# A change to a kernel

A Trainium2 kernel in raw Bass. Each change is traced through the code before it is run; then its result is given, and at the end why.

## The inputs

From the reference program:

~~~python
D_MODEL = 1024
BATCH = 1
SEQ = 512
DEPTH = 1
CHUNK = 64
MEM_LEN = 256
EPS = 1e-6
S5_WIDTH = D_MODEL // 2
S5_GROUP_DIM = 16
S5_GROUPS = S5_WIDTH // S5_GROUP_DIM
S5_STATE = 64
SGU_WIDTH = D_MODEL // 2
SGU_GROUPS = 4
SGU_GROUP_DIM = SGU_WIDTH // SGU_GROUPS
SGU_BLOCK = 2 * CHUNK
XA_HEADS = 4
XA_HEAD_DIM = 128
XA_WIDTH = XA_HEADS * XA_HEAD_DIM
N_BRANCHES = 3
D_FF = -(-8 * D_MODEL // (3 * 256)) * 256
SPLITS = (S5_WIDTH, S5_WIDTH + SGU_WIDTH, S5_WIDTH + 2 * SGU_WIDTH,
          S5_WIDTH + 2 * SGU_WIDTH + XA_WIDTH)
IN_WIDTH = S5_WIDTH + 2 * SGU_WIDTH + XA_WIDTH + N_BRANCHES * D_MODEL
kernel_name = "hybrid_s5_gmlp_memxattn_block"
~~~

The reference program's inputs, by name, type and shape:

~~~text
x: float32 [1, 512, 1024]
mem: float32 [1, 256, 1024]
g_mix: float32 [1, 1024]
w_in: float32 [1, 1024, 5120]
b_gate: float32 [1, 3072]
a_re: float32 [1, 32, 64]
a_im: float32 [1, 32, 64]
log_dt: float32 [1, 32]
bm_re: float32 [1, 32, 64, 16]
bm_im: float32 [1, 32, 64, 16]
cm_re: float32 [1, 32, 16, 64]
cm_im: float32 [1, 32, 16, 64]
d_skip: float32 [1, 512]
w_glu: float32 [1, 512, 512]
b_glu: float32 [1, 512]
g_sgu: float32 [1, 512]
beta_sgu: float32 [1, 512]
w_s: float32 [1, 4, 128, 128]
b_s: float32 [1, 4, 128]
g_mem: float32 [1, 1024]
w_kv: float32 [1, 1024, 1024]
w_a_out: float32 [1, 512, 1024]
w_b_out: float32 [1, 512, 1024]
w_c_out: float32 [1, 512, 1024]
w_out: float32 [1, 1024, 1024]
g_ffn: float32 [1, 1024]
w_gate: float32 [1, 1024, 2816]
w_up: float32 [1, 1024, 2816]
w_down: float32 [1, 2816, 1024]
g_final: float32 [1024]
~~~

## The kernel

This version passes the check below. Parts that the changes do not touch are left out, as marked.

~~~python
from contextlib import ExitStack
import concourse.bass as bass
import numpy as np
from concourse import mybir
P = 128
D = 1024
T = 512
M = 256
KD = D // P
WB = 512
KB = WB // P
FF = 2816
KF = FF // P
HEADS = 4
EPS = 1e-6
SCALE = 128.0 ** -0.5
TILE = 1024
BLOCKS = 16
ROUND = 4
ROUNDS = BLOCKS // ROUND
L = 4
NC = T // L
CH = 32
T_ZA, T_ZV = 0, 4
T_QK = 8
T_VU = 16
T_J1 = 24
T_J2 = T_J1 + 6 * 4
T_GLU = T_J2 + 2
T_WO = T_J2 + 14
T_FF = T_WO + KD
T_DN = T_FF + 4 * (KF // 2)
TILES = T_DN + KF
WARM_UP = 24
RAW = 2
NS = 2
C_GMIX, C_GMEM, C_GFFN, C_GFIN = 0, 8, 16, 24
C_BGATE = 32
C_BGLU = C_BGATE + 24
C_ID = C_BGLU + 4
C_ARE = C_ID + P
C_AIM, C_LDT = C_ARE + 16, C_ARE + 32
PADDED = BLOCKS + ROUND
C_BRE = C_ARE + 48
C_BIM = C_BRE + 16 * PADDED
C_CRE = C_BIM + 16 * PADDED
C_CIM = C_CRE + 256
C_D = C_CIM + 256
N_SMALL = C_D + 16
TWO_PI = 2 * np.pi
ROUNDER = 12582912.0
PI_HI = 6.28125
PI_MID = float(np.float32(round((TWO_PI - PI_HI) * 2 ** 20) / 2 ** 20))
PI_LO = float(np.float32(TWO_PI - PI_HI - PI_MID))
HALF_PI = float(np.float32(np.pi / 2))
SIN_MAX = 3.1415925
def build(nc, xt_d, mem_d, small_d, sgu_d, w_d, out_d):
    F = mybir.dt.float32
    R = mybir.dt.float32r
    ACT = mybir.ActivationFunctionType
    ALU = mybir.AluOpType
    AX = mybir.AxisListType.X
    ds = bass.ds
    with ExitStack() as ctx:
        def sem(name):
            return ctx.enter_context(nc.semaphore(name))
        base = (nc.sbuf_base + 63) // 64 * 64
        def at(name, off, shape, dt=F):
            return nc.alloc_sbuf_tensor_at(name, shape, dt, offset=off)
        o_raw = base
        o_hi = o_raw + RAW * 4096
        o_lo = o_hi + NS * 4096
        o_x = o_lo + NS * 4096
        o_h = o_x + 16384
        o_a = o_h + 32768
        o_b = o_a + 16384
        o_c = o_b + 32768
        o_u = o_c + 32768
        o_e = o_u + 8192
        o_f = o_e + 16384
        o_g = o_f + 8192
        o_s = o_g + 6144
        o_d = o_s + (N_SMALL * 4 + 63) // 64 * 64
        raw = at("raw", o_raw, [P, RAW, TILE])
        w_hi = at("w_hi", o_hi, [P, NS, TILE], R)
        w_lo = at("w_lo", o_lo, [P, NS, TILE], R)
        xT = at("xT", o_x, [P, KD, T])
        h_hi = at("h_hi", o_h, [P, KD, T], R)
        h_lo = at("h_lo", o_h + 16384, [P, KD, T], R)
        osq = at("osq", o_h, [P, KD, T])
        osum = at("osum", o_h + 16384, [P, 2, T])
        spread = at("spread", o_h + 20480, [P, 4, P])
        last_hi = at("last_hi", o_h + 22528, [P, TILE], R)
        last_lo = at("last_lo", o_h + 26624, [P, TILE], R)
        memf = at("memf", o_a, [P, KD, M])
        qT = at("qT", o_a, [P, HEADS, T])
        kT = at("kT", o_a + 8192, [P, HEADS, M])
        vM = at("vM", o_a + 12288, [P, 2, WB])
        mgf = at("mgf", o_a, [P, KD, T])
        vtok = at("vtok", o_b, [P, 4, WB])
        ug = at("ug", o_b + 8192, [P, KB, T])
        sgu = at("sgu", o_b + 16384, [P, 4, WB])
        prob = at("prob", o_b + 24576, [P, 8, M])
        bb_tmp = at("bb_tmp", o_b + 24576, [P, 4, BLOCKS, 16])
        ba = [at(f"ba{i}", o_b + 2048 * i, [P, ROUND, L, CH]) for i in range(2)]
        gt = [at(f"gt{i}", o_b + 4096 + 2048 * i, [P, ROUND, P]) for i in range(2)]
        ca = [at(f"ca{i}", o_b + 8192 + 4096 * i, [P, ROUND, L + 1, CH]) for i in range(2)]
        toep = at("toep", o_b + 16384, [P, ROUND, P])
        uc = at("uc", o_b + 18432, [P, ROUND, NC])
        rot = [at(f"rot{i}", o_b + 20480 + 2048 * i, [P, ROUND, NC]) for i in range(4)]
        st = [at(f"st{i}", o_b + 28672 + 2048 * i, [P, ROUND, NC]) for i in range(2)]
        ya_hi = at("ya_hi", o_b, [P, KB, T], R)
        ya_lo = at("ya_lo", o_b + 8192, [P, KB, T], R)
        y2f = at("y2f", o_b + 16384, [P, 2, T])
        mg_hi = at("mg_hi", o_b, [P, KD, T], R)
        mg_lo = at("mg_lo", o_b + 16384, [P, KD, T], R)
        m_hi = at("m_hi", o_c, [P, KD, M], R)
        m_lo = at("m_lo", o_c + 8192, [P, KD, M], R)
        yb_hi = at("yb_hi", o_c, [P, KB, T], R)
        yb_lo = at("yb_lo", o_c + 8192, [P, KB, T], R)
        y2_hi = at("y2_hi", o_c, [P, KB, T], R)
        y2_lo = at("y2_lo", o_c + 8192, [P, KB, T], R)
        tab_tmp = at("tab_tmp", o_c + 16384, [P, 4, BLOCKS, NC // 2])
        o_hiT = at("o_hiT", o_c + 16384, [P, HEADS, T], R)
        o_loT = at("o_loT", o_c + 24576, [P, HEADS, T], R)
        uT = at("uT", o_u, [P, KB, T])
        act_hi = at("act_hi", o_a, [P, KF, T], R)
        act_lo = at("act_lo", o_a + KF * T * 4, [P, KF, T], R)
        assert o_a + 2 * KF * T * 4 == o_e
        cosT = at("cosT", o_e, [P, BLOCKS, NC])
        sinT = at("sinT", o_e + 8192, [P, BLOCKS, NC])
        silu = at("silu", o_e, [P, 2, T])
        actf = at("actf", o_e + 4096, [P, 2, T])
        zg = at("zg", o_e, [P, 4, T])
        std = at("std", o_e + 10240, [P, T])
        mstd = at("mstd", o_f, [P, M])
        mrstd = at("mrstd", o_f + 1024, [P, M])
        pT = at("pT", o_f, [P, 2, 2, T])
        yaf = at("yaf", o_f, [P, KB, T])
        mf = at("mf", o_f, [P, 2, T])
        sq = at("sq", o_g, [P, 2, T])
        sqsum = at("sqsum", o_g + 4096, [P, T])
        th = at("th", o_g, [P, 2, T])
        prod = at("prod", o_g + 4096, [P, T])
        small = at("small", o_s, [P, N_SMALL])
        s5p = at("s5p", o_d, [P, 20, PADDED])
        o_d2 = o_d + 1600
        ones = at("ones", o_d2, [P, P])
        rstd = at("rstd", o_d2 + 512, [P, T])
        o_d3 = o_d2 + 2560
        (eps, hbias, stats, mv, vrs, vstd, smx, snm, ssum, srec, tstd, trstd, mtstd, mtrstd) = (
            at(n, o_d3 + 128 * i, shape) for i, (n, shape) in enumerate((
                ("eps", [P, 1]), ("hbias", [P, 28]), ("stats", [P, 4, 6]), ("mv", [P, 4, 2]), ("vrs", [P, 4]),
                ("vstd", [P, 4]), ("smx", [P, 16]), ("snm", [P, 16]), ("ssum", [P, 16]), ("srec", [P, 16]),
                ("tstd", [P, 4]), ("trstd", [P, 4]), ("mtstd", [P, 2]), ("mtrstd", [P, 2]))))
        assert o_d3 + 128 * 14 <= nc.sbuf_usable_end, o_d3 + 128 * 14 - nc.sbuf_usable_end
        bank = [ctx.enter_context(nc.psum_tensor(f"bank{i}", [P, T], F)) for i in range(8)]
        ident = small[:, C_ID:C_ID + P]
        def fv(t):
            return t.bitcast(F)
        def flat(ap):
            return ap.rearrange("p a b -> p (a b)")
        def sems(names):
            return [sem(n) for n in names.split()]
        raw_loaded = [sem(f"raw_loaded{i}") for i in range(RAW)]
        w_rounded, w_ready, w_half = sems("w_rounded w_ready w_half")
        w_used = sem("w_used")
        x_loaded = [sem(f"x_loaded{i}") for i in range(4)]
        vec_loaded, small_loaded, mem_loaded, sgu_loaded = sems("vec_loaded small_loaded mem_loaded sgu_loaded")
        consts, wst_masked = sems("consts wst_masked")
        dve_step = sem("dve_step")
        norms = {n: dict(zip(("sq", "sum", "ssq", "std", "hi", "lo"),
                             sems(" ".join(f"{n}_{k}" for k in ("sq", "sum", "ssq", "std", "hi", "lo")))))
                 for n in ("x", "m", "f")}
        tok_ssq, tok_std, rstd_ready, mrstd_ready = sems("tok_ssq tok_std rstd_ready mrstd_ready")
        za_taken, zv_taken, zq_taken, k_taken, v_taken, zu_scaled, zu_ready = sems(
            "za_taken zv_taken zq_taken k_taken v_taken zu_scaled zu_ready")
        var_ready, vstd_ready, vln_ready = sems("var_ready vstd_ready vln_ready")
        sgu_done, sgu_taken, yb_f, yb_hi_s, yb_lo_s = sems("sgu_done sgu_taken yb_f yb_hi_s yb_lo_s")
        sc_done, mx_ready, exp_done, p_ready = sems("sc_done mx_ready exp_done p_ready")
        pt_done, pt_act, pt_dve, pv_done, o_hi_s, o_lo_s = sems("pt_done pt_act pt_dve pv_done o_hi_s o_lo_s")
        dt_ready, ang_ready, trig_ready = sems("dt_ready ang_ready trig_ready")
        j1_g, j1_th, j1_merge = sems("j1_g j1_th j1_merge")
        uc_ready, bc_ready, gt_done, gt_ready, vin_done, st_ready, y_done, y_taken = sems(
            "uc_ready bc_ready gt_done gt_ready vin_done st_ready y_done y_taken")
        ya_hi_s, ya_lo_s, glu_th, y2_f, y2_hi_s, y2_lo_s = sems("ya_hi_s ya_lo_s glu_th y2_f y2_hi_s y2_lo_s")
        j2_g, j2_th, j2_prod, j2_m, j2_hi, j2_lo = sems("j2_g j2_th j2_prod j2_m j2_hi j2_lo")
        x1_ready = sem("x1_ready")
        ff_g, ff_u, ff_silu, ff_act, ff_hi, ff_lo = sems("ff_g ff_u ff_silu ff_act ff_hi ff_lo")
        dn_part, part_taken = sems("dn_part part_taken")
        dn_done, x2_ready, x2_sq, sum_dve, sum_pool, xg_ready = sems(
            "dn_done x2_ready x2_sq sum_dve sum_pool xg_ready")
        o_ssq, o_std, diag_ready, o_wide, o_rstd = sems("o_ssq o_std diag_ready o_wide o_rstd")
        out_dve, out_pool, out_stored = sems("out_dve out_pool out_stored")
        OUT_DVE, OUT_POOL = range(0, 6), range(6, KD)
        HALF = T // 2
        HALVES = (slice(0, HALF), slice(HALF, T))
        def before(eng, *sems):
            for x in sems:
                eng.drain().then_inc(x, 1)
        SCORE_BANK, PT_BANK = (0, 2, 0, 0), (2, 2, 0, 2)
        SGU_BANK = (6, 7, 0, 1)
        J2_TILE = [T_J2 + t for t in (0, 1, 4, 5, 8, 9, 10, 11)]
        J2_OUT = [T_J2 + t for t in (6, 7, 12, 13)]
        WIDE_BANKS = ((1, 2), (3, 4))
        Y_BANK, G_BANK = (2, 3, 6, 7), (0, 1, 4, 5)
        class Steps:
            def __init__(self, eng, s):
                self.eng, self.s, self.base, self.n = eng, s, 0, 0
            def go(self, ins):
                ins.then_inc(self.s, 1)
                self.n += 1
            def wait(self):
                self.eng.wait_ge(self.s, self.base + self.n)
            def link(self, ins):
                self.go(ins)
                self.wait()
            def enter(self, i, per):
                self.outer, self.per = self.base + self.n, per
                self.base, self.n = self.base + self.n + i * per, 0
            def leave(self, count):
                assert self.n == self.per, self.n
                self.base, self.n = self.outer + count * self.per, 0
        block = ctx.enter_context(nc.Block())
        @block.sync
        def _(sp):
            def load_weights(s, t, tile):
                sp.dma_start(raw[:, s, :], tile).then_inc(raw_loaded[s], 16)
            def load_x(i):
                sp.dma_start(xT[:, 2 * i:2 * i + 2, :], xt_d[:, 2 * i:2 * i + 2, :]).then_inc(x_loaded[i], 16)
            sp.dma_start(small[:, 0:C_ARE], small_d[:, 0:C_ARE]).then_inc(vec_loaded, 16)
            load_x(0)
            load_weights(0, 0, w_d[0, :, :])
            load_x(1)
            load_x(2)
            load_x(3)
            load_weights(1, 1, w_d[1, :, :])
            def next_weights(t):
                sp.wait_ge(w_ready, t + 1 - RAW)
                load_weights(t % RAW, t, w_d[t, :, :])
            next_weights(2)
            sp.dma_start(memf[:, :, :], mem_d).then_inc(mem_loaded, 16)
            next_weights(3)
            sp.dma_start(small[:, C_ARE:N_SMALL], small_d[:, C_ARE:N_SMALL]).then_inc(small_loaded, 16)
            next_weights(4)
            sp.dma_start(sgu[:, :, :], sgu_d).then_inc(sgu_loaded, 16)
            next_weights(5)
            with nc.sync.Fori(3, TILES // RAW) as i:
                for s in range(RAW):
                    sp.wait_ge(w_ready, i * RAW + (s + 1 - RAW))
                    load_weights(s, i * RAW + s, w_d[ds(i * RAW + s, 1), :, :].rearrange("a p n -> p (a n)"))
            for h, tokens in enumerate(HALVES):
                for k in (0, 1, 6, 2, 3, 7, 4, 5):
                    if k in OUT_DVE:
                        sp.wait_ge(out_dve, len(OUT_DVE) * h + k + 1)
                    else:
                        sp.wait_ge(out_pool, len(OUT_POOL) * h + k - OUT_POOL[0] + 1)
                    sp.dma_start(out_d[k, :, tokens], xT[:, k, tokens]).then_inc(out_stored, 16)
            sp.wait_ge(out_stored, 2 * 16 * KD)
        @block.gpsimd
        def _(pool):
            nc.gpsimd.memset(ones[:, :], 1.0)
            nc.gpsimd.memset(eps[:, :], EPS).then_inc(consts, 1)
            def low_weights(s, t):
                pool.wait_ge(w_rounded, t + 1)
                nc.gpsimd.tensor_tensor(w_lo[:, s, :], raw[:, s, :], fv(w_hi[:, s, :]),
                                        ALU.subtract).then_inc(w_ready, 1)
            def low_weights_in_halves(s, t):
                pool.wait_ge(w_rounded, t + 1)
                for j, done in enumerate((w_half, w_ready)):
                    c = slice(j * TILE // 2, (j + 1) * TILE // 2)
                    nc.gpsimd.tensor_tensor(w_lo[:, s, c], raw[:, s, c], fv(w_hi[:, s, c]),
                                            ALU.subtract).then_inc(done, 1)
            for t in range(NS):
                low_weights_in_halves(t, t)
            with nc.gpsimd.Fori(1, T_QK // NS) as i:
                for s in range(NS):
                    low_weights(s, i * NS + s)
            pool.wait_ge(sgu_loaded, 16)
            wst = sgu[:, 3, :].rearrange("p (g t) -> p g t", g=4)
            nc.gpsimd.affine_select(out=wst, in_=wst, pattern=[[0, 4], [1, P]], compare_op=ALU.is_ge,
                                    fill=0.0, base=0, channel_multiplier=-1).then_inc(wst_masked, 1)
            with nc.gpsimd.Fori(T_QK // NS, T_J1 // NS) as i:
                for s in range(NS):
                    low_weights_in_halves(s, i * NS + s)
            with nc.gpsimd.Fori(T_J1 // NS, TILES // NS - 1) as i:
                for s in range(NS):
                    low_weights(s, i * NS + s)
            low_weights(0, TILES - 2)
            pool.wait_ge(w_rounded, TILES)
            nc.gpsimd.tensor_tensor(last_lo[:, :], raw[:, 1, :], fv(last_hi[:, :]), ALU.subtract).then_inc(w_ready, 1)
            def sum_odd(h, tokens):
                pool.wait_ge(x2_sq, KD * h + 4)
                nc.gpsimd.tensor_tensor(osum[:, 1, tokens], osq[:, 1, tokens], osq[:, 3, tokens], ALU.add
                                        ).then_inc(sum_pool, 1)
                pool.wait_ge(x2_sq, KD * h + 6)
                pool.wait_ge(sum_pool, 2 * h + 1)
                nc.gpsimd.tensor_tensor(osum[:, 1, tokens], osum[:, 1, tokens], osq[:, 5, tokens], ALU.add
                                        ).then_inc(sum_pool, 1)
            def scale_out(h, tokens):
                pool.wait_ge(o_rstd, h + 1)
                for k in OUT_POOL:
                    pool.wait_ge(xg_ready, len(OUT_POOL) * h + k - OUT_POOL[0] + 1)
                    nc.gpsimd.tensor_tensor(xT[:, k, tokens], xT[:, k, tokens], rstd[:, tokens], ALU.mult
                                            ).then_inc(out_pool, 1)
            for step in (sum_odd, scale_out):
                for h, tokens in enumerate(HALVES):
                    step(h, tokens)
        @block.scalar
        def _(act):
            def round_weights(t, m=0, per=0):
                slot = t % NS
                act.wait_ge(raw_loaded[slot], 16 * (per // 2) * m + 16 * (t // 2 + 1))
                if t >= NS:
                    act.wait_ge(w_used, per * m + (t + 1 - NS))
                nc.scalar.activation(w_hi[:, slot, :], raw[:, slot, :], ACT.Copy).then_inc(w_rounded, 1)
            def square(s, src, k, width):
                if k >= 2:
                    act.wait_ge(s["sum"], k - 1)
                nc.scalar.activation(sq[:, k % 2, 0:width], src, ACT.Square).then_inc(s["sq"], 1)
            def root(out, src):
                return nc.scalar.activation(out, src, ACT.Sqrt, bias=eps[:, 0:1], scale=1.0 / D)
            def round_tile(s, dst, src, gain, k):
                nc.scalar.activation(dst[:, k, :], src[:, k, :], ACT.Copy,
                                     scale=small[:, gain + k:gain + k + 1]).then_inc(s["hi"], 1)
            act.wait_ge(consts, 1)
            nc.scalar.activation(tstd[:, 0:1], ones[:, 0:1], ACT.Copy)
            act.wait_ge(vec_loaded, 16)
            for k in range(KD):
                if k % 2 == 0:
# ... lines 331 to 334 left out
            for k in range(KD):
                square(norms["x"], xT[:, k, :], k, T)
                if k == 3:
                    round_weights(T_ZA + 2)
            act.wait_ge(mem_loaded, 16)
            for k in range(KD):
                round_tile(norms["m"], m_hi, memf, C_GMEM, k)
# ... lines 342 to 348 left out
            act.wait_ge(tok_ssq, 1)
            root(tstd[:, :], bank[6][:, 0:4]).then_inc(tok_std, 1)
            round_weights(T_ZV)
            act.wait_ge(norms["m"]["ssq"], 1)
# ... lines 353 to 355 left out
            round_weights(T_ZV + 1)
            act.wait_ge(small_loaded, 16)
            nc.scalar.activation(s5p[:, 0, 0:16], small[:, C_LDT:C_LDT + 16], ACT.Exp).then_inc(dt_ready, 1)
            round_weights(T_ZV + 2)
# ... lines 360 to 368 left out
            for c in range(4):
                nc.scalar.activation(vtok[:, c, :], bank[4 + c][:, :], ACT.Gelu_apprx_tanh,
                                     scale=trstd[:, c:c + 1]).then_inc(zv_taken, 1)
            for t in range(2, 6):
                round_weights(T_QK + t)
            act.wait_ge(var_ready, 4)
            nc.scalar.activation(vstd[:, :], mv[:, :, 1], ACT.Sqrt, bias=eps[:, 0:1]).then_inc(vstd_ready, 1)
            for t in range(6, 10):
                round_weights(T_QK + t)
            def softmax_exp(h):
                for tt in range(4):
                    act.wait_ge(mx_ready, 2 * h + tt // 2 + 1)
                    if h >= 2:
                        act.wait_ge(pt_done, h - 1)
                    i = 4 * h + tt
                    b = SCORE_BANK[h] + tt // 2
                    nc.scalar.activation(prob[:, i % 8, :], bank[b][:, (tt % 2) * M:(tt % 2 + 1) * M], ACT.Exp,
                                         bias=snm[:, i:i + 1], scale=SCALE, accum_out=ssum[:, i:i + 1]
                                         ).then_inc(exp_done, 1)
            def gelu_u(c):
                act.wait_ge(zu_scaled, c + 1)
                nc.scalar.activation(ug[:, c, :], ug[:, c, :], ACT.Gelu_apprx_tanh).then_inc(zu_ready, 1)
            def take_pt(h):
                act.wait_ge(pt_done, h + 1)
                if h >= 2:
                    act.wait_ge(pv_done, h - 1)
                nc.scalar.activation(pT[:, h % 2, 0, :], bank[PT_BANK[h]][:, :], ACT.Copy).then_inc(pt_act, 1)
            def round_o(h):
                act.wait_ge(pv_done, h + 1)
                nc.scalar.activation(o_hiT[:, h, :], bank[4 + h % 2][:, :], ACT.Copy).then_inc(o_hi_s, 1)
            def round_yb(g):
                act.wait_ge(yb_f, g + 1)
                nc.scalar.activation(yb_hi[:, g, :], ug[:, g, :], ACT.Copy).then_inc(yb_hi_s, 1)
            softmax_exp(0)
            softmax_exp(1)
# ... lines 404 to 430 left out
            def half_tanh(buf, src, bias):
                return nc.scalar.activation(buf, src, ACT.Tanh, bias=bias, scale=0.5)
            def gate(n, m, done, col):
                act.wait_ge(j1_g, 4 * m + (done + 1))
                half_tanh(th[:, n, :], th[:, n, :], hbias[:, ds(2 * m + (col + n), 1)]).then_inc(j1_th, 1)
            with nc.scalar.Fori(0, ROUNDS) as m:
                for n in range(2):
                    round_weights(T_J1 + 2 + n, m, 6)
# ... lines 439 to 441 left out
                for q in range(ROUND):
                    for j in range(L):
                        src = uT[32 * q:32 * q + 32, ds(m, 1), :].rearrange("p a (c j) -> p (a c) j", j=L)
                        ins = nc.scalar.activation(uc[32 * j:32 * j + 32, q, :], src[:, :, j], ACT.Copy)
                ins.then_inc(uc_ready, 1)
                for j in range(4, 7):
# ... lines 448 to 460 left out
            for c in range(KB):
                nc.scalar.activation(ya_hi[:, c, :], yaf[:, c, :], ACT.Copy).then_inc(ya_hi_s, 1)
            def gate0(g):
                act.wait_ge(j2_g, g + 1)
                half_tanh(zg[:, g % 4, :], zg[:, g % 4, :], hbias[:, g:g + 1]).then_inc(j2_th, 1)
            def round_merged(g):
                act.wait_ge(j2_m, g + 1)
                nc.scalar.activation(mg_hi[:, g, :], mf[:, g % 2, :], ACT.Copy).then_inc(j2_hi, 1)
            for n in range(2):
                round_weights(T_J2 + 2 + n)
                gate0(n)
            for t in range(2):
# ... lines 473 to 478 left out
                for c in (2 * t, 2 * t + 1):
                    act.wait_ge(y2_f, c + 1)
                    nc.scalar.activation(y2_hi[:, c, :], y2f[:, c % 2, :], ACT.Copy).then_inc(y2_hi_s, 1)
            for n in range(2):
                round_weights(T_J2 + 6 + n)
                gate0(2 + n)
            for g in (0, 2):
                round_weights(T_J2 + 8 + g // 2)
                round_merged(g)
                round_merged(g + 1)
            for n in range(4):
                round_weights(T_J2 + 10 + n)
                gate0(4 + n)
            for g in (4, 6):
                round_weights(T_WO + g // 2 - 2)
                round_merged(g)
                round_merged(g + 1)
            s = norms["f"]
            for k in range(KD):
                round_weights(T_WO + k + 2)
                act.wait_ge(x1_ready, k + 5)
                round_tile(s, h_hi, xT, C_GFFN, k)
                act.wait_ge(s["sum"], max(k, 1))
                nc.scalar.activation(sq[:, k % 2, :], xT[:, k, :], ACT.Square).then_inc(s["sq"], 1)
            round_weights(T_FF + 2)
            act.wait_ge(s["ssq"], 1)
            root(std[:, :], bank[4][:, :]).then_inc(s["std"], 1)
            with nc.scalar.Fori(0, KF // 2) as i:
                def round_hidden(n):
                    act.wait_ge(ff_act, 2 * i + (n + 1))
                    nc.scalar.activation(act_hi[:, ds(2 * i + n, 1), :], actf[:, n:n + 1, :], ACT.Copy
                                         ).then_inc(ff_hi, 1)
                round_weights(T_FF + 3, i, 4)
                round_weights(T_FF + 4, i, 4)
                for n in range(2):
                    act.wait_ge(ff_g, 2 * i + (n + 2))
                    nc.scalar.activation(silu[:, n, :], silu[:, n, :], ACT.Silu).then_inc(ff_silu, 1)
                round_hidden(0)
                round_weights(T_FF + 5, i, 4)
                round_hidden(1)
                round_weights(T_FF + 6, i, 4)
            with nc.scalar.Fori(0, KF // 2 - 2) as i:
                for j in range(2):
                    round_weights(T_DN + 3 + j, i, 2)
            act.wait_ge(raw_loaded[1], 16 * (TILES // 2))
            nc.scalar.activation(last_hi[:, :], raw[:, 1, :], ACT.Copy).then_inc(w_rounded, 1)
            def square_x2(h, k):
                act.wait_ge(x2_ready, KD * h + k + 1)
                nc.scalar.activation(osq[:, k, HALVES[h]], xT[:, k, HALVES[h]], ACT.Square).then_inc(x2_sq, 1)
            def times_gain(h):
                for k in OUT_POOL:
                    act.wait_ge(x2_sq, KD * h + k + 1)
                    nc.scalar.activation(xT[:, k, HALVES[h]], xT[:, k, HALVES[h]], ACT.Copy,
                                         scale=small[:, C_GFIN + k:C_GFIN + k + 1]).then_inc(xg_ready, 1)
            def last_root(h):
                act.wait_ge(o_ssq, h + 1)
                root(tstd[:, 2 * h:2 * h + 2], bank[0][:, 0:2]).then_inc(o_std, 1)
            def take_wide(h):
                act.wait_ge(o_wide, 2 * h + 2)
                nc.scalar.activation(rstd[:, HALVES[h]], bank[WIDE_BANKS[h][1]][:, 0:HALF], ACT.Copy
                                     ).then_inc(o_rstd, 1)
            for k in range(KD):
                square_x2(0, k)
            times_gain(0)
            for k in range(KD):
                square_x2(1, k)
                if k == 3:
                    last_root(0)
            times_gain(1)
            take_wide(0)
            last_root(1)
            take_wide(1)
        @block.vector
        def _(dve):
            V = nc.vector
            steps = Steps(dve, dve_step)
            go, link = steps.go, steps.link
            def tt(out, a, b, op):
                return V.tensor_tensor(out, a, b, op)
            def add_square(s, k, width, value):
                dve.wait_ge(s["sq"], value)
                if k == 0:
                    V.tensor_copy(sqsum[:, 0:width], sq[:, 0, 0:width]).then_inc(s["sum"], 1)
                else:
                    dve.wait_ge(s["sum"], k)
                    tt(sqsum[:, 0:width], sqsum[:, 0:width], sq[:, k % 2, 0:width], ALU.add).then_inc(s["sum"], 1)
            def low_tile(s, hi, lo, src, gain, k):
                dve.wait_ge(s["hi"], k + 1)
                V.scalar_tensor_tensor(lo[:, k, :], src[:, k, :], small[:, gain + k:gain + k + 1], fv(hi[:, k, :]),
                                       ALU.mult, ALU.subtract).then_inc(s["lo"], 1)
            dve.wait_ge(vec_loaded, 16)
            for k in range(KD):
                if k % 2 == 0:
                    dve.wait_ge(x_loaded[k // 2], 16)
                low_tile(norms["x"], h_hi, h_lo, xT, C_GMIX, k)
            for k in range(KD):
                add_square(norms["x"], k, T, k + 1)
            dve.wait_ge(mem_loaded, 16)
            for k in range(KD):
                low_tile(norms["m"], m_hi, m_lo, memf, C_GMEM, k)
# ... lines 579 to 584 left out
            dve.wait_ge(tok_std, 1)
            V.reciprocal(trstd[:, :], tstd[:, :]).then_inc(rstd_ready, 1)
            for c in range(3):
                dve.wait_ge(w_used, T_ZA + c + 1)
# ... lines 589 to 597 left out
            are, aim = small[:, C_ARE:C_ARE + 16], small[:, C_AIM:C_AIM + 16]
            dve.wait_ge(small_loaded, 16)
            go(V.memset(s5p[:, 8:10, BLOCKS:PADDED], 0.0))
            dve.wait_ge(dt_ready, 1)
            go(tt(XR, are, DT, ALU.mult))
            link(tt(TH, aim, DT, ALU.mult))
            link(V.tensor_scalar(T0, TH, 1.0 / TWO_PI, ROUNDER, ALU.mult, ALU.add))
            link(V.tensor_scalar(T1, T0, ROUNDER, None, ALU.subtract))
            link(V.scalar_tensor_tensor(T0, T1, -PI_HI, TH, ALU.mult, ALU.add))
            link(V.scalar_tensor_tensor(T2, T1, -PI_MID, T0, ALU.mult, ALU.add))
            link(V.scalar_tensor_tensor(T0, T1, -PI_LO, T2, ALU.mult, ALU.add))
            link(V.tensor_scalar(RR, T0, SIN_MAX, -SIN_MAX, ALU.min, ALU.max))
            link(V.tensor_scalar(T1, RR, -1.0, None, ALU.mult))
            link(tt(T2, T1, RR, ALU.max))
            V.tensor_scalar(RC, T2, -1.0, HALF_PI, ALU.mult, ALU.add).then_inc(ang_ready, 1)
# ... lines 613 to 617 left out
            steps.wait()
            go(V.tensor_scalar(T2, ARE, -1.0, None, ALU.add))
            link(tt(T3, T0, T1, ALU.add))
            link(V.reciprocal(T4, T3))
# ... lines 622 to 628 left out
            steps.wait()
            link(tt(T3, T0, T1, ALU.subtract))
            link(tt(FIM, T3, T4, ALU.mult))
            def wide(v, n):
                return v.unsqueeze(2).to_broadcast([P, BLOCKS, n])
# ... lines 634 to 639 left out
            steps.wait()
            go(tt(bre, bb_tmp[:, 0, :, :], bb_tmp[:, 1, :, :], ALU.subtract))
            go(tt(bim, bb_tmp[:, 2, :, :], bb_tmp[:, 3, :, :], ALU.add))
            cim = small[:, C_CIM:C_CIM + 256]
            link(V.tensor_scalar(cim, cim, -1.0, None, ALU.mult))
            link(tt(T0, MAG, MAG, ALU.mult))
            link(tt(M4, T0, T0, ALU.mult))
            def turn_squared(re, im, rs, is_):
                go(tt(T0, rs, rs, ALU.mult))
                go(tt(T1, is_, is_, ALU.mult))
                go(V.scalar_tensor_tensor(T2, rs, 2.0, is_, ALU.mult, ALU.mult))
                steps.wait()
                go(tt(re, T0, T1, ALU.subtract))
                link(V.tensor_copy(im, T2))
            turn_squared(ER, EI, CS, SN)
# ... lines 655 to 658 left out
            while n < NC:
# ... lines 660 to 664 left out
                steps.wait()
                go(tt(cosT[:, :, n:2 * n], q[0], q[1], ALU.subtract))
                link(tt(sinT[:, :, n:2 * n], q[2], q[3], ALU.add))
                n *= 2
# ... lines 669 to 675 left out
            link(V.reciprocal(vrs[:, :], vstd[:, :]))
            dve.wait_ge(sgu_loaded, 16)
            for c in range(4):
                link(V.tensor_scalar(vtok[:, c, :], vtok[:, c, :], mv[:, c, 0:1], vrs[:, c:c + 1],
                                     ALU.subtract, ALU.mult))
                link(tt(vtok[:, c, :], vtok[:, c, :], sgu[:, 0, :], ALU.mult))
                tt(vtok[:, c, :], vtok[:, c, :], sgu[:, 1, :], ALU.add).then_inc(vln_ready, 1)
# ... lines 683 to 688 left out
            def head_max(h):
                for half in range(2):
                    i = 4 * h + 2 * half
                    dve.wait_ge(sc_done, 2 * h + half + 1)
                    b = SCORE_BANK[h] + half
                    link(V.tensor_reduce(smx[:, i:i + 2], bank[b][:, :].rearrange("p (a m) -> p a m", m=M),
                                         AX, ALU.max))
                    V.tensor_scalar(snm[:, i:i + 2], smx[:, i:i + 2], -SCALE, None, ALU.mult
                                    ).then_inc(mx_ready, 1)
            def head_scale(h):
                dve.wait_ge(exp_done, 4 * h + 4)
                link(V.reciprocal(srec[:, 4 * h:4 * h + 4], ssum[:, 4 * h:4 * h + 4]))
                for t4 in range(4):
                    i = 4 * h + t4
                    V.tensor_scalar(prob[:, i % 8, :], prob[:, i % 8, :], srec[:, i:i + 1], None, ALU.mult
                                    ).then_inc(p_ready, 1)
            def take_pt(h):
                dve.wait_ge(pt_done, h + 1)
                if h >= 2:
                    dve.wait_ge(pv_done, h - 1)
                V.tensor_copy(pT[:, h % 2, 1, :], bank[PT_BANK[h] + 1][:, :]).then_inc(pt_dve, 1)
            def low_o(h):
                dve.wait_ge(o_hi_s, h + 1)
                tt(o_loT[:, h, :], bank[4 + h % 2][:, :], fv(o_hiT[:, h, :]), ALU.subtract).then_inc(o_lo_s, 1)
            def scale_u(c):
                dve.wait_ge(w_used, T_VU + 2 * c + 2)
                tt(ug[:, c, :], bank[6 + c % 2][:, :], rstd[:, :], ALU.mult).then_inc(zu_scaled, 1)
            def gated(g):
                dve.wait_ge(sgu_done, g + 1)
                b = SGU_BANK[g]
                bias = sgu[:, 2, g * P:(g + 1) * P].unsqueeze(1).to_broadcast([P, 4, P])
                tt(prod[:, :].rearrange("p (b t) -> p b t", b=4), bank[b][:, :].rearrange("p (b t) -> p b t", b=4),
                   bias, ALU.add).then_inc(sgu_taken, 1)
                dve.wait_ge(sgu_taken, g + 1)
                dve.wait_ge(zu_ready, g + 1)
                tt(ug[:, g, :], prod[:, :], ug[:, g, :], ALU.mult).then_inc(yb_f, 1)
                dve.wait_ge(yb_f, g + 1)
            def low_yb(g):
                dve.wait_ge(yb_hi_s, g + 1)
                tt(yb_lo[:, g, :], ug[:, g, :], fv(yb_hi[:, g, :]), ALU.subtract).then_inc(yb_lo_s, 1)
            head_max(0)
            head_max(1)
# ... lines 731 to 741 left out
            for c in range(2):
                V.tensor_scalar(vM[:, c, :], bank[4 + c][:, :], mtrstd[:, c:c + 1], None, ALU.mult
                                ).then_inc(v_taken, 1)
            scale_u(3)
# ... lines 746 to 765 left out
            def b_powers(b0):
# ... lines 767 to 773 left out
                for j in range(L - 2, -1, -1):
# ... lines 775 to 778 left out
                    steps.wait()
                    go(tt(ba[0][:, :, j, :], q[0], q[1], ALU.subtract))
                    link(tt(ba[1][:, :, j, :], q[2], q[3], ALU.add))
            def decay_of(b0):
                return (*(s5p[:, i, :][:, ds(b0, 4)].unsqueeze(2).to_broadcast([P, ROUND, CH]) for i in (8, 9)),
                        [rot[j][:, :, 0:CH] for j in range(4)])
            b_powers(0)
            def blk(v, m):
                return v[:, ds(4 * m, 4)]
            with nc.vector.Fori(0, ROUNDS) as m:
                steps.enter(m, 75)
                dve.wait_ge(y_done, m + 1)
# ... lines 791 to 797 left out
                for j in range(1, L + 1):
# ... lines 799 to 803 left out
                    go(tt(ca[0][:, :, j, :], q[0], q[1], ALU.add))
                    ins = tt(ca[1][:, :, j, :], q[2], q[3], ALU.subtract)
                    if j < L:
                        link(ins)
                    else:
                        ins.then_inc(bc_ready, 1)
                def scale_gate(n, idx):
                    dve.wait_ge(w_used, 6 * m + (T_J1 + (0, 1, 3, 4)[idx] + 1))
                    dve.wait_ge(j1_merge, 4 * m + (1 if idx < 2 else idx))
                    tt(th[:, n, :], bank[n][:, :], rstd[:, :], ALU.mult).then_inc(j1_g, 1)
                scale_gate(0, 0)
                scale_gate(1, 1)
                def merge(first, n):
                    val = 4 * m + ((0 if first else 2) + n + 1)
                    dve.wait_ge(w_used, 6 * m + (T_J1 + (3 if first else 6)))
                    dve.wait_ge(j1_th, val)
                    dst = mgf[:, ds(2 * m + n, 1), :].rearrange("p a t -> p (a t)")
                    if first:
                        V.scalar_tensor_tensor(dst, th[:, n, :], 1.0, bank[2 + n][:, :], ALU.add, ALU.mult
                                               ).then_inc(j1_merge, 1)
                    else:
                        V.scalar_tensor_tensor(prod[:, :], th[:, n, :], 1.0, bank[2 + n][:, :], ALU.add,
                                               ALU.mult).then_inc(j1_merge, 1)
# ... lines 827 to 878 left out
            def scale_gate0(g):
                dve.wait_ge(w_used, J2_TILE[g] + 1)
                if g >= 4:
                    dve.wait_ge(j2_prod, g - 3)
                tt(zg[:, g % 4, :], bank[G_BANK[g % 4]][:, :], rstd[:, :], ALU.mult).then_inc(j2_g, 1)
            def merge0(g):
                dve.wait_ge(w_used, J2_OUT[g // 2] + 1)
                dve.wait_ge(j2_th, g + 1)
                if g:
                    dve.wait_ge(j2_m, g)
                V.scalar_tensor_tensor(prod[:, :], zg[:, g % 4, :], 1.0, bank[Y_BANK[g % 4]][:, :],
                                       ALU.add, ALU.mult).then_inc(j2_prod, 1)
                dve.wait_ge(j2_prod, g + 1)
                if g >= 2:
                    dve.wait_ge(j2_lo, g - 1)
                V.scalar_tensor_tensor(mf[:, g % 2, :], prod[:, :], 0.5, mgf[:, g, :], ALU.mult, ALU.add
                                       ).then_inc(j2_m, 1)
            def low_merged(g):
                dve.wait_ge(j2_hi, g + 1)
                tt(mg_lo[:, g, :], mf[:, g % 2, :], fv(mg_hi[:, g, :]), ALU.subtract).then_inc(j2_lo, 1)
            scale_gate0(0)
            for c in range(KB):
                dve.wait_ge(ya_hi_s, c + 1)
                tt(ya_lo[:, c, :], yaf[:, c, :], fv(ya_hi[:, c, :]), ALU.subtract).then_inc(ya_lo_s, 1)
            scale_gate0(1)
            for t in range(2):
# ... lines 905 to 910 left out
                for c in (2 * t, 2 * t + 1):
                    dve.wait_ge(y2_hi_s, c + 1)
                    tt(y2_lo[:, c, :], y2f[:, c % 2, :], fv(y2_hi[:, c, :]), ALU.subtract).then_inc(y2_lo_s, 1)
            dve.wait_ge(y2_lo_s, KB)
            for h4 in (0, 4):
# ... lines 916 to 927 left out
            with nc.vector.Fori(0, 2) as i:
                for c in range(4):
# ... lines 930 to 934 left out
                    V.scalar_tensor_tensor(h_lo[:, ds(4 * i + c, 1), :].rearrange("p a t -> p (a t)"), xi,
                                           small[:, ds(4 * i + (C_GFFN + c), 1)],
                                           fv(h_hi[:, ds(4 * i + c, 1), :]).rearrange("p a t -> p (a t)"),
                                           ALU.mult, ALU.subtract).then_inc(s["lo"], 1)
                    dve.wait_ge(s["sq"], 4 * i + (c + 1))
                    dve.wait_ge(s["sum"], 4 * i + (c + 1))
# ... lines 941 to 946 left out
            with nc.vector.Fori(0, KF // 2) as i:
# ... lines 948 to 957 left out
                for n in range(2):
                    dve.wait_ge(ff_hi, 2 * i + (n + 1))
                    tt(act_lo[:, ds(2 * i + n, 1), :], actf[:, n:n + 1, :], fv(act_hi[:, ds(2 * i + n, 1), :]),
                       ALU.subtract).then_inc(ff_lo, 1)
            def add_x1(h, k):
                tokens = HALVES[h]
                dve.wait_ge(dn_done, KD * h + k + 1)
                tt(xT[:, k, tokens], bank[k][:, tokens], xT[:, k, tokens], ALU.add).then_inc(x2_ready, 1)
                if k in (3, 5, 7):
                    dve.wait_ge(x2_sq, KD * h + k)
                    if k > 3:
                        dve.wait_ge(sum_dve, 3 * h + k // 2 - 1)
                    tt(osum[:, 0, tokens], osq[:, 0, tokens] if k == 3 else osum[:, 0, tokens],
                       osq[:, k - 1, tokens], ALU.add).then_inc(sum_dve, 1)
            def spread_root(h):
                dve.wait_ge(o_std, h + 1)
                c = slice(2 * h, 2 * h + 2)
                link(V.reciprocal(trstd[:, c], tstd[:, c]))
                tt(spread[:, c, :], ident.unsqueeze(1).to_broadcast([P, 2, P]),
                   trstd[:, c].unsqueeze(2).to_broadcast([P, 2, P]), ALU.mult).then_inc(diag_ready, 1)
            def scale_out(h, tiles):
                dve.wait_ge(o_wide, 2 * h + 1)
                for k in tiles:
                    V.scalar_tensor_tensor(xT[:, k, HALVES[h]], xT[:, k, HALVES[h]],
                                           small[:, C_GFIN + k:C_GFIN + k + 1], bank[WIDE_BANKS[h][0]][:, 0:HALF],
                                           ALU.mult, ALU.mult).then_inc(out_dve, 1)
            for k in range(KD):
                if k < KD - 1:
                    dve.wait_ge(dn_part, k + 1)
                else:
                    dve.wait_ge(w_used, T_DN + KF - 2)
                tt(xT[:, k, :], bank[k][:, :], xT[:, k, :], ALU.add).then_inc(part_taken, 1)
            dve.wait_ge(part_taken, KD)
# ... lines 991 to 1002 left out
        def _(pe):
            mm = nc.tensor.matmul
            def product(out, a, b, first, last):
                mm(out, a[0], b[0], start=first, stop=False)
                mm(out, a[0], b[1], start=False, stop=False)
                return mm(out, a[1], b[0], start=False, stop=last)
            def weight(slot, k, c0, n, width):
                lo = k * width + c0
                return w_hi[:, slot % NS, lo:lo + n], w_lo[:, slot % NS, lo:lo + n]
            def pair(hi, lo, k):
                return hi[:, k, :], lo[:, k, :]
            def column_tile(out, slot, x, kn, c0=0, width=P):
                for k in range(kn):
                    ins = product(out, weight(slot, k, c0, P, width), x(k), k == 0, k == kn - 1)
                return ins
            def tile_ready(t):
                pe.wait_ge(w_ready, t + 1)
            def h(k):
                return pair(h_hi, h_lo, k)
            def column_tile_in_halves(t, out, x):
                pe.wait_ge(w_half, t + 1 if t < NS else t - T_QK + NS + 1)
                for k in range(KD):
                    if k == KD // 2:
                        tile_ready(t)
                    ins = product(out, weight(t, k, 0, P, P), x(k), k == 0, k == KD - 1)
                return ins
            def square_sum(s, b, width, count):
                pe.wait_ge(s["sum"], count)
                mm(bank[b][:, 0:width], ones[:, :], sqsum[:, 0:width], start=True, stop=True).then_inc(s["ssq"], 1)
            def token_sum(n):
                for t in range(n):
                    ins = mm(bank[6][:, t:t + 1], sqsum[:, t * P:(t + 1) * P], ones[:, 0:1], start=True, stop=True)
                ins.then_inc(tok_ssq, 1)
            def h_when_ready(k):
                pe.wait_ge(norms["x"]["lo"], k + 1)
                return h(k)
# ... lines 1039 to 1070 left out
            def scores(head):
                for half in range(2):
                    b = SCORE_BANK[head] + half
                    for j in range(2):
                        t0 = (2 * half + j) * P
                        ins = mm(bank[b][:, j * M:(j + 1) * M], qT[:, head, t0:t0 + P], kT[:, head, :],
                                 start=True, stop=True)
                    ins.then_inc(sc_done, 1)
            def transposes(head):
                pe.wait_ge(p_ready, 4 * head + 4)
                for half in range(2):
                    b = PT_BANK[head] + half
                    for t in range(4):
                        ins = nc.tensor.transpose(bank[b][:, t * P:(t + 1) * P],
                                                  prob[:, (4 * head + t) % 8, half * P:(half + 1) * P], ident)
                ins.then_inc(pt_done, 1)
            def values(head):
                pe.wait_ge(pt_act, head + 1)
                pe.wait_ge(pt_dve, head + 1)
                for half in range(2):
                    ins = mm(bank[4 + head % 2][:, :], vM[:, half, head * P:(head + 1) * P], pT[:, head % 2, half, :],
                             start=half == 0, stop=half == 1)
                ins.then_inc(pv_done, 1)
            def value_weights(t):
                tile = T_VU + 2 * t
                pe.wait_ge(w_half, tile - T_QK + NS + 1)
                for j in range(2):
                    if j == 1:
                        tile_ready(tile)
                    k = 2 * t + j
                    for c in range(2):
                        ins = product(bank[4 + c][:, :], [x[:, c * P:(c + 1) * P] for x in pair(m_hi, m_lo, k)],
                                      weight(0, j, 0, WB, WB), k == 0, k == KD - 1)
                ins.then_inc(w_used, 1)
            def zu(c):
                if c >= 2:
                    pe.wait_ge(zu_scaled, c - 1)
                column_tile_in_halves(T_VU + 2 * c + 1, bank[6 + c % 2][:, :], h).then_inc(w_used, 1)
# ... lines 1109 to 1153 left out
            with nc.tensor.Fori(0, ROUNDS) as m:
                def gate(j, b, free):
                    pe.wait_ge(w_ready, 6 * m + (T_J1 + j + 1))
                    pe.wait_ge(j1_g, 4 * m + free)
                    column_tile(bank[b][:, :], j, h, KD).then_inc(w_used, 1)
                def outs(j0, hi, lo, ready, free):
                    pe.wait_ge(w_ready, 6 * m + (T_J1 + j0 + 1))
                    for n in range(2):
                        pe.wait_ge(j1_merge, 4 * m + free[n])
                        pe.wait_ge(ready, HEADS)
                        ins = column_tile(bank[2 + n][:, :], j0, lambda k: pair(hi, lo, k), KB, n * P, 2 * P)
                    ins.then_inc(w_used, 1)
# ... lines 1166 to 1196 left out
            def gate0(g):
                tile_ready(J2_TILE[g])
                if g >= 4:
                    pe.wait_ge(j2_g, g - 3)
                column_tile(bank[G_BANK[g % 4]][:, :], J2_TILE[g] % NS, h, KD).then_inc(w_used, 1)
# ... lines 1202 to 1225 left out
            with nc.tensor.Fori(0, 2) as i:
                def merged(k):
                    pe.wait_ge(j2_lo, k + 1)
                    return pair(mg_hi, mg_lo, k)
                for c in range(4):
                    pe.wait_ge(x1_ready, 4 * i + (c + 1))
                    pe.wait_ge(w_ready, 4 * i + (T_WO + c + 1))
                    column_tile(bank[c][:, :], c, merged if c == 0 else lambda k: pair(mg_hi, mg_lo, k), KD
                                ).then_inc(w_used, 1)
            def feed(i, g, free):
                for n in range(2):
                    pe.wait_ge(free, 2 * i + 1)
                    pe.wait_ge(w_ready, 4 * i + (T_FF + 2 * g + n + 1))
                    column_tile(bank[2 * g + n][:, :], n, h, KD).then_inc(w_used, 1)
            for n in range(2):
# ... lines 1241 to 1250 left out
            def down(slot, n, x, first, last):
                return product(bank[n][:, :], weight(slot, 0, n * P, P, 0), x, first, last)
            for k in range(2):
                tile_ready(T_DN + k)
                for n in (4, 5, 6, 7, 0, 1, 2, 3):
                    if k == 0 and n == 0:
                        pe.wait_ge(ff_g, KF + 1)
                        pe.wait_ge(ff_u, KF + 1)
                    pe.wait_ge(ff_lo, k + 2)
                    ins = down(k, n, pair(act_hi, act_lo, k), k == 0, False)
                ins.then_inc(w_used, 1)
            pe.wait_ge(ff_lo, KF - 1)
            with nc.tensor.Fori(1, KF // 2 - 2) as i:
                for j in range(2):
                    pe.wait_ge(w_ready, 2 * i + (T_DN + j + 1))
                    x = [a[:, ds(2 * i + j, 1), :].rearrange("p a t -> p (a t)") for a in (act_hi, act_lo)]
                    for n in range(KD):
# ... lines 1268 to 1276 left out
            def last_products(h, n):
                cols = slice(n * P, (n + 1) * P)
                weights = ((w_hi[:, 0, cols], w_lo[:, 0, cols]), (last_hi[:, cols], last_lo[:, cols]))
                for k, w in zip((KF - 2, KF - 1), weights):
                    x = act_hi[:, k, HALVES[h]], act_lo[:, k, HALVES[h]]
                    ins = product(bank[n][:, HALVES[h]], w, x, k == KF - 2, k == KF - 1)
                ins.then_inc(dn_done, 1)
            def last_sum(h):
                pe.wait_ge(sum_dve, 3 * h + 3)
                pe.wait_ge(sum_pool, 2 * h + 2)
                pe.wait_ge(x2_sq, KD * h + KD)
                sums = (osum[:, 0, HALVES[h]], osum[:, 1, HALVES[h]], osq[:, KD - 1, HALVES[h]])
                for t in range(HALF // P):
                    for i, x in enumerate(sums):
                        ins = mm(bank[0][:, t:t + 1], x[:, t * P:(t + 1) * P], ones[:, 0:1],
                                 start=i == 0, stop=i == len(sums) - 1)
                ins.then_inc(o_ssq, 1)
            def widen(h):
                pe.wait_ge(diag_ready, h + 1)
                for b in WIDE_BANKS[h]:
                    mm(bank[b][:, 0:HALF], ones[:, :], flat(spread[:, 2 * h:2 * h + 2, :]), start=True, stop=True
                       ).then_inc(o_wide, 1)
            pe.wait_ge(ff_lo, KF + 1)
            tile_ready(TILES - 1)
            for n in range(KD):
# ... lines 1302 to 1318 left out
    def columns(w, c, n=1):
        part = w[:, c * P:(c + n) * P].reshape(-1, P, n * P)
        tiles.append(part.transpose(1, 0, 2).reshape(P, TILE))
    def rows(w, k, n=1):
        tiles.append(w[k * P:(k + n) * P].reshape(n, P, -1).transpose(1, 0, 2).reshape(P, TILE))
# ... lines 1324 to 1357 left out
def kernel(**inputs):
# ... lines 1359 to 1361 left out
    def feature_major(x, n):
        return np.ascontiguousarray(x.reshape(n, KD, P).transpose(2, 1, 0))
    def states(v):
        return v.reshape(BLOCKS, P).T
    def vector(v):
        return v.reshape(-1, P).T
    def b_rows(v):
        return v.reshape(BLOCKS, P, 16).transpose(1, 0, 2).reshape(P, 256)
    def c_rows(v):
        return b_rows(v.transpose(0, 2, 1))
    def padded(v):
        return np.pad(v, ((0, 0), (0, 16 * ROUND)))
    skip = np.tile(a["d_skip"][0].reshape(BLOCKS, CH).T, (L, 1))
# ... lines 1375 to 1391 left out
    args = [nc.dram_tensor(n, x.shape, mybir.dt.from_np(x.dtype), kind="ExternalInput").ap()
            for n, x in arrays.items()]
    out = nc.dram_tensor("out_dram", (KD, P, T), mybir.dt.float32, kind="ExternalOutput").ap()
# ... lines 1395 to 1398 left out
~~~

## The check

Each version is built for the chip and then run in the instruction-level simulator with its race detector on. The run must end, and the outputs must be finite and agree with the reference within bounds. A version can fail by a data race, a semaphore race, a deadlock, NaN or inf, wrong values, a read of memory that it has not written, or a refusal by the build. The simulator fills memory that was never written with NaN and refuses most reads of bytes that still belong to an earlier tile. The race detector takes semaphore waits and drains, with what follows from them, as order. Queue order serves between TensorE's matmuls and transposes, except in the row-tile case below; on another engine it does not order a compute instruction's write after an earlier compute instruction's read, whatever the distance. It also counts as data races, when nothing orders them, two engines on one PSUM bank and 32-partition quadrant, reads included; two matmuls from different row tiles of one tiling mode into one bank and quadrant; and two Pool instructions in which different Q7 cores both read or both write the same 16 partitions, the cores being counted from each operand's start partition. A wait on an engine's compute instruction covers its earlier compute instructions. Most reads of SBUF or PSUM bytes last written under another tensor's name are refused, padding included.

## Change 1, to the kernel above

~~~diff
--- before.py
+++ after.py
@@ -90,6 +90,7 @@
         osq = at("osq", o_h, [P, KD, T])
         osum = at("osum", o_h + 16384, [P, 2, T])
         spread = at("spread", o_h + 20480, [P, 4, P])
+        last_raw = at("last_raw", o_h, [P, TILE])
         last_hi = at("last_hi", o_h + 22528, [P, TILE], R)
         last_lo = at("last_lo", o_h + 26624, [P, TILE], R)
         memf = at("memf", o_a, [P, KD, M])
@@ -166,7 +167,8 @@
         w_rounded, w_ready, w_half = sems("w_rounded w_ready w_half")
         w_used = sem("w_used")
         x_loaded = [sem(f"x_loaded{i}") for i in range(4)]
-        vec_loaded, small_loaded, mem_loaded, sgu_loaded = sems("vec_loaded small_loaded mem_loaded sgu_loaded")
+        vec_loaded, small_loaded, mem_loaded, sgu_loaded, last_loaded = sems(
+            "vec_loaded small_loaded mem_loaded sgu_loaded last_loaded")
         consts, wst_masked = sems("consts wst_masked")
         dve_step = sem("dve_step")
         norms = {n: dict(zip(("sq", "sum", "ssq", "std", "hi", "lo"),
@@ -245,10 +247,13 @@
             next_weights(4)
             sp.dma_start(sgu[:, :, :], sgu_d).then_inc(sgu_loaded, 16)
             next_weights(5)
-            with nc.sync.Fori(3, TILES // RAW) as i:
+            with nc.sync.Fori(3, TILES // RAW - 1) as i:
                 for s in range(RAW):
                     sp.wait_ge(w_ready, i * RAW + (s + 1 - RAW))
                     load_weights(s, i * RAW + s, w_d[ds(i * RAW + s, 1), :, :].rearrange("a p n -> p (a n)"))
+            next_weights(TILES - 2)
+            sp.wait_ge(w_used, T_DN)
+            sp.dma_start(last_raw[:, :], w_d[TILES - 1, :, :]).then_inc(last_loaded, 16)
             for h, tokens in enumerate(HALVES):
                 for k in (0, 1, 6, 2, 3, 7, 4, 5):
                     if k in OUT_DVE:
@@ -261,8 +266,8 @@
         def _(pool):
             nc.gpsimd.memset(ones[:, :], 1.0)
             nc.gpsimd.memset(eps[:, :], EPS).then_inc(consts, 1)
-            def low_weights(s, t):
-                pool.wait_ge(w_rounded, t + 1)
+            def low_weights(s, t, rounded=None):
+                pool.wait_ge(w_rounded, t + 1 if rounded is None else rounded)
                 nc.gpsimd.tensor_tensor(w_lo[:, s, :], raw[:, s, :], fv(w_hi[:, s, :]),
                                         ALU.subtract).then_inc(w_ready, 1)
             def low_weights_in_halves(s, t):
@@ -286,9 +291,10 @@
             with nc.gpsimd.Fori(T_J1 // NS, TILES // NS - 1) as i:
                 for s in range(NS):
                     low_weights(s, i * NS + s)
-            low_weights(0, TILES - 2)
-            pool.wait_ge(w_rounded, TILES)
-            nc.gpsimd.tensor_tensor(last_lo[:, :], raw[:, 1, :], fv(last_hi[:, :]), ALU.subtract).then_inc(w_ready, 1)
+            pool.wait_ge(w_rounded, TILES - 1)
+            nc.gpsimd.tensor_tensor(last_lo[:, :], last_raw[:, :], fv(last_hi[:, :]), ALU.subtract
+                                    ).then_inc(w_ready, 1)
+            low_weights(0, TILES - 2, TILES)
             def sum_odd(h, tokens):
                 pool.wait_ge(x2_sq, KD * h + 4)
                 nc.gpsimd.tensor_tensor(osum[:, 1, tokens], osq[:, 1, tokens], osq[:, 3, tokens], ALU.add
@@ -517,11 +523,14 @@
                 round_weights(T_FF + 5, i, 4)
                 round_hidden(1)
                 round_weights(T_FF + 6, i, 4)
-            with nc.scalar.Fori(0, KF // 2 - 2) as i:
+            with nc.scalar.Fori(0, KF // 2 - 3) as i:
                 for j in range(2):
                     round_weights(T_DN + 3 + j, i, 2)
-            act.wait_ge(raw_loaded[1], 16 * (TILES // 2))
-            nc.scalar.activation(last_hi[:, :], raw[:, 1, :], ACT.Copy).then_inc(w_rounded, 1)
+            round_weights(T_DN + KF - 3)
+            act.wait_ge(last_loaded, 16)
+            nc.scalar.activation(last_hi[:, :], last_raw[:, :], ACT.Copy).then_inc(w_rounded, 1)
+            round_weights(T_DN + KF - 2)
+            nc.scalar.activation(tstd[:, :], trstd[:, :], ACT.Sqrt)
             def square_x2(h, k):
                 act.wait_ge(x2_ready, KD * h + k + 1)
                 nc.scalar.activation(osq[:, k, HALVES[h]], xT[:, k, HALVES[h]], ACT.Square).then_inc(x2_sq, 1)
~~~

### Trace

1. The diff, hunk by hunk.
 - Hunk 1: new name `last_raw` at `o_h`, `[P, TILE]`, 4096 bytes. It overlays `h_hi[:, 0:2, :]` and `osq[:, 0:2, :]`.
 - Hunk 2: new semaphore `last_loaded`.
 - Hunk 3 (SP): the load loop ends one trip earlier. Then come `next_weights(TILES - 2)`, a wait on `w_used`, and a DMA of tile `TILES - 1` into `last_raw`.
 - Hunk 4 (Pool): `low_weights` gains an optional `rounded` value.
 - Hunk 5 (Pool): `last_lo` is now computed from `last_raw` before tile `TILES - 2` is lowered. The `w_rounded` values become TILES-1 and then TILES.
 - Hunk 6 (ACT): the rounding loop has one trip fewer. Then come tile 133, `last_hi` from `last_raw`, tile 134, and a new Sqrt from `trstd` into `tstd`.

2. Constants. T_J1 = 24, T_J2 = 48, T_WO = 62, T_FF = 70, T_DN = 70 + 44 = 114, TILES = 136. `last_raw` spans o_h to o_h+4096. `osum` starts at +16384, `spread` at +20480, `last_hi` at +22528 and `last_lo` at +26624, so none of these four touches it. No SBUF growth results. One more semaphore joins roughly 113, against the 256 on the core, of which some are reserved.

3. SP loop. `Fori(3, 67)` has first trip i=3 (tiles 6, 7), a middle trip i=30 (tiles 60, 61) and last trip i=66 (tiles 132, 133). `next_weights(134)` waits `w_ready >= 133` and loads slot 0. Slot 0 last held tile 132, whose Pool read is the 133rd `w_ready` increment, and Pool waited on its rounding by ACT (`w_rounded` 133). So `raw[:, 0, :]` is free. `raw_loaded[0]` ends at 16*68 and `raw_loaded[1]` at 16*67. No load of slot 1 is left unconsumed: 133 is its final tile.

4. Does the DMA into `last_raw` overwrite `h_hi` while it is still read? The last readers are the `feed` matmuls, tiles 70 + 4*10 + 3 = 113 at most. Each ends in `.then_inc(w_used, 1)`, so `w_used >= 114` covers them; the Trainium skill says matmuls complete in program order. The earlier wait `w_ready >= 133` is stronger: it implies `w_rounded` 133, for which ACT waited `w_used >= 131`. The DVE reads of `h_hi` for `h_lo` precede those matmuls through the `lo` semaphore; that wait in the FFN phase is in lines left out, but a matmul on `h_lo` requires it, and the diff leaves it alone. ACT wrote `h_hi` before DVE read it. Every old access is behind the DMA.

5. ACT rounding. The FFN loop ends at T_FF + 6 + 40 = 116. `Fori(0, 8)` rounds 117, 118 at i=0, 125, 126 at i=4, and 131, 132 at i=7. Next, `round_weights(133)`: slot 1, `raw_loaded[1] >= 16*67` (matches step 3), `w_used >= 132`, meaning tile 131 has left slot 1. `w_rounded` becomes 134. Then `act.wait_ge(last_loaded, 16)` takes the full count of the one DMA on that semaphore, and `last_hi` is written: 135. Then `round_weights(134)`: slot 0, `raw_loaded[0] >= 16*68`, `w_used >= 133`, so tile 132 is out of slot 0: 136. The three values agree with the loads.

6. `last_hi` and `last_lo` lie in old `h_lo` bytes. `last_loaded` reaches ACT only after SP's waits from step 4, so all `h_lo` reads are past; Pool gets the same order from `w_rounded >= 135`.

7. Pool order. The loop lowers 24 through 133, the last on `w_rounded >= 134`. Then `pool.wait_ge(w_rounded, TILES - 1)` = 135 is exactly the `last_hi` increment, and `last_lo` gives `w_ready` 135. Then `low_weights(0, 134, 136)` waits for tile 134's rounding and gives `w_ready` 136. Its write of `w_lo[:, 0, :]` follows ACT's `w_used >= 133`. All ordinary calls pass `rounded=None` and keep `t + 1`, loop expressions included.

8. `w_ready` 135 now means the last tile, not tile 134. Can PE take tile 134 on it? `last_products` is the reader of `w_hi[:, 0, cols]` for KF-2, and before it stands `tile_ready(TILES - 1)`, which is 136. The printed loop covers k = 2 to 17; lines 1268 to 1276 must carry 18 and 19, since DVE waits `w_used` at T_DN+KF-2 = 134, the count after tile 133. `last_products` opens k = KF-2 with the first flag, so 134 belongs there. The swapped order is hidden behind 136, and no wait of SP goes beyond 133.

9. Can `osq` be written while `last_raw` is still read? ACT's `square_x2(0, 0)` writes `osq[:, 0, 0:256]` after `x2_ready >= 1`. DVE made that after `dn_done >= 1`, PE after `w_ready >= 136`, Pool after `last_lo`. The same chain orders ACT's own read of `last_raw` (its 135th `w_rounded`) before the write, so queue order on ACT is not relied upon. The names also hold: DMA writes `last_raw` and it is read as `last_raw`; later `osq` is written as `osq` before its reads by DVE and Pool, each behind `x2_sq`.

10. The added Sqrt. It reads all four columns of `trstd`, written by `V.reciprocal(trstd[:, :], tstd[:, :])`. ACT has since waited on later DVE increments such as `ff_act`, which cover that write and also DVE's read of `tstd`. The values are reciprocals of positive roots, so the result is finite. The next write of `tstd` is `last_root(0)`, columns 0:2, behind `o_ssq >= 1`; PE gave that after `x2_sq >= 8`, from ACT instructions after the Sqrt. Columns 2:4 are behind `o_ssq >= 2`. DVE's write of `trstd[:, 0:2]` in `spread_root` waits `o_std`, again a later ACT instruction. DVE reads only `tstd` columns freshly rooted. Immediate bias and SBUF fp32 operands are ordinary for ScalarE.

11. Deadlock. SP's load of 134 needs `w_ready` 133, which needs `w_rounded` 133 and PE through tile 130. `w_used >= 114` is already met by then. ACT's tile 133 needs PE through 131, which needs `w_ready` 132. `last_hi` needs SP only. ACT's tile 134 needs PE through 132, needing `w_ready` 133. PE's tile 133 needs `w_ready` 134, given before Pool stops at 135. Every need points backwards. The output stores follow the new DMA on SP and need results of PE, which need `last_loaded` first; SP has issued it by then.

12. Semaphore order. `w_rounded` is raised by ACT alone, `w_ready` by Pool alone, and `last_loaded` by one DMA. Each `raw_loaded` slot has one load in flight, since SP waits for the former tile to be consumed.

13. Weighing. No fault appears in the buffers, counts or ordering. The riskiest new access is the DMA into `last_raw` over `h_hi`, closed by `sp.wait_ge(w_used, T_DN)`; its later reuse as `osq` is closed by `tile_ready(TILES - 1)`. The forecast is that the version passes.

Verdict before the run: it passes the check (chance of passing: 94 in 100).

### Result

The version passed the check.

## Why change 1 passed

A near version failed with a semaphore race:

~~~text
SemaphoreRace: SP (I-184) increments semaphore 101:raw_loaded1 from 1072 to 1088 and is not ordered after Activation (I-1043)'s wait for it >= 1072, which can be met by SP (I-178) (incremented it to 1072) and also by this update: on hardware the wait may pass after either.
~~~

From that version to this one:

~~~diff
--- before.py
+++ after.py
@@ -168,5 +168,6 @@
         w_used = sem("w_used")
         x_loaded = [sem(f"x_loaded{i}") for i in range(4)]
-        vec_loaded, small_loaded, mem_loaded, sgu_loaded = sems("vec_loaded small_loaded mem_loaded sgu_loaded")
+        vec_loaded, small_loaded, mem_loaded, sgu_loaded, last_loaded = sems(
+            "vec_loaded small_loaded mem_loaded sgu_loaded last_loaded")
         consts, wst_masked = sems("consts wst_masked")
         dve_step = sem("dve_step")
@@ -253,5 +254,5 @@
             next_weights(TILES - 2)
             sp.wait_ge(w_used, T_DN)
-            sp.dma_start(last_raw[:, :], w_d[TILES - 1, :, :]).then_inc(raw_loaded[1], 16)
+            sp.dma_start(last_raw[:, :], w_d[TILES - 1, :, :]).then_inc(last_loaded, 16)
             for h, tokens in enumerate(HALVES):
                 for k in (0, 1, 6, 2, 3, 7, 4, 5):
@@ -527,5 +528,5 @@
                     round_weights(T_DN + 3 + j, i, 2)
             round_weights(T_DN + KF - 3)
-            act.wait_ge(raw_loaded[1], 16 * (TILES // 2))
+            act.wait_ge(last_loaded, 16)
             nc.scalar.activation(last_hi[:, :], last_raw[:, :], ACT.Copy).then_inc(w_rounded, 1)
             round_weights(T_DN + KF - 2)
~~~

The fragile place is the DMA of tile 135 into `last_raw`. It no longer waits for tile 133 to leave `raw[:, 1, :]`. SP's last waits before it are `w_ready >= 133`, which covers tiles up to 132, and `sp.wait_ge(w_used, T_DN)`, which is 114. Neither follows ACT's wait for tile 133 in `round_weights(T_DN + KF - 3)`, `raw_loaded[1] >= 16*67` = 1072.

In the near version this DMA incremented `raw_loaded[1]`. The message names exactly that: SP (I-184) takes `raw_loaded1` from 1072 to 1088 while Activation (I-1043) may still wait for 1072. Here `.then_inc(last_loaded, 16)` and `act.wait_ge(last_loaded, 16)` give the early load its own semaphore, so 1072 can come only from tiles up to 133.

The kernel before the change kept one semaphore safely. Its load of tile 135 waited `w_ready >= 134`, which follows ACT's rounding of 133.

The deciding rule comes from the message: an increment that can also meet a wait must be ordered after that wait or after the increments that the wait counts; in the near version it is ordered after neither. The Trainium skill's DMA page gives the hazard on the chip: two DMAs in flight on one semaphore can fill the count before the first has landed. The near version on a chip: not run; stale data is possible.

The bytes are safe too: the wait at 114 follows the last `feed` product, and `tile_ready(TILES - 1)` puts `osq` after both reads of `last_raw`.

The trace in hindsight. The forecast was right. Steps 5 and 12 decided it: step 5 put the waits of tile 133 (`16*67`) and of the last tile (`last_loaded`) on different semaphores, and step 12 found "Each `raw_loaded` slot has one load in flight". Step 13 ranked the overlay on `h_hi` as the main risk and did not single out the separate semaphore, where the near version broke. Step 4 leaned on a left-out FFN wait for `h_lo`, and step 8 inferred tiles 132 and 133 from lines left out. The pass settles both for the checker, along with the added Sqrt of step 10 and the absence of deadlock in step 11.

To carry over. When a DMA is moved to another buffer so that it can issue earlier, check whether its old semaphore still has a consumer waiting on the preceding load, with neither that wait nor that load's completion covered by the new waits; if so, a semaphore of its own cures it, as here.
